# A change to a kernel

A Trainium2 kernel in raw Bass. Each change is traced through the code before it is run; then its result is given, and at the end why.

## The inputs

From the reference program:

~~~python
D_MODEL = 1024
BATCH = 1
SEQ = 1024
DEPTH = 1
CHUNK = 64
Q_BLOCK = 128
FOX_HEAD_DIM = 64
FOX_WIDTH = D_MODEL // 2
FOX_HEADS = FOX_WIDTH // FOX_HEAD_DIM
MLSTM_HEAD_DIM = 128
MLSTM_WIDTH = D_MODEL - FOX_WIDTH
MLSTM_HEADS = MLSTM_WIDTH // MLSTM_HEAD_DIM
MIX_WIDTH = FOX_WIDTH + MLSTM_WIDTH
CONV_WIDTH = 4
D_FF = 2816
N_MOD = 9
EPS = 1e-6
IN_SIZES = (FOX_WIDTH, FOX_WIDTH, FOX_WIDTH, FOX_HEADS,
            MLSTM_WIDTH, MLSTM_WIDTH, MLSTM_WIDTH, MLSTM_WIDTH, MLSTM_HEADS, MLSTM_HEADS)
IN_COLS = sum(IN_SIZES)
kernel_name = 'hymba_fox_mlstm_macaron_adaln'
_drawn_inputs = setup_inputs
def setup_inputs(seed: int = 0) -> dict:
    key = jax.random.key(seed)
    ks = jax.random.split(key, 20)
    f32 = jnp.float32
    def dense(k, shape, fan_in):
        return jax.random.normal(k, shape, f32) * fan_in ** -0.5
    def small(k, shape, s=0.02):
        return jax.random.normal(k, shape, f32) * s
    L = DEPTH
    return {
        'x': jax.random.normal(ks[0], (BATCH, SEQ, D_MODEL), f32),
        'c': jax.random.normal(ks[1], (BATCH, D_MODEL), f32),
        'w_ada': dense(ks[2], (L, D_MODEL, N_MOD * D_MODEL), D_MODEL),
        'b_ada': small(ks[3], (L, N_MOD * D_MODEL)),
        'w_ffn1_in': dense(ks[4], (L, D_MODEL, 2 * D_FF), D_MODEL),
        'w_ffn1_out': dense(ks[5], (L, D_FF, D_MODEL), D_FF),
        'w_mix_in': dense(ks[6], (L, D_MODEL, IN_COLS), D_MODEL),
        'b_fox_f': jnp.linspace(1.0, 5.0, FOX_HEADS, dtype=f32)[None] + small(ks[7], (L, FOX_HEADS), 0.1),
        'b_m_i': small(ks[8], (L, MLSTM_HEADS), 0.1),
        'b_m_f': jnp.linspace(3.0, 6.0, MLSTM_HEADS, dtype=f32)[None] + small(ks[9], (L, MLSTM_HEADS), 0.1),
        'w_conv': dense(ks[10], (L, CONV_WIDTH, 2 * MLSTM_WIDTH), CONV_WIDTH),
        'b_conv': small(ks[11], (L, 2 * MLSTM_WIDTH)),
        'g_mhn': 1.0 + small(ks[12], (L, MLSTM_WIDTH)),
        'w_mix_out': dense(ks[13], (L, MIX_WIDTH, D_MODEL), MIX_WIDTH),
        'w_ffn2_in': dense(ks[14], (L, D_MODEL, 2 * D_FF), D_MODEL),
        'w_ffn2_out': dense(ks[15], (L, D_FF, D_MODEL), D_FF),
        'g_final': 1.0 + small(ks[16], (D_MODEL,)),
    }
def setup_inputs(seed=0):
    import zlib
    import numpy as np
    out = dict(_drawn_inputs(seed))
    spreads = {}
    factors = {'b_m_i': 64.0, 'b_conv': 8.0, 'g_mhn': 24.86, 'g_final': 2.836}
    for name, (base, spread) in spreads.items():
        noise = np.random.default_rng([zlib.crc32(name.encode()), seed]).standard_normal(out[name].shape)
        drawn = base * np.exp(spread * noise) if base else spread * noise
        out[name] = jnp.asarray(drawn.astype(out[name].dtype))
    for name, factor in factors.items():
        out[name] = (out[name] * factor).astype(out[name].dtype)
    return out
~~~

## The kernel

This version passes the check below. Parts that the changes do not touch are left out, as marked.

~~~python
from contextlib import ExitStack
import concourse.bass as bass
from concourse import mybir
F32 = mybir.dt.float32
F32R = mybir.dt.float32r
BF16 = mybir.dt.bfloat16
ALU = mybir.AluOpType
ACT = mybir.ActivationFunctionType
AX = mybir.AxisListType
P = 128
BANK = 512
EPS = 1e-6
NEG = -1e30
class Core:
# ... lines 15 to 28 left out
        self.KD = self.D // P
        self.NS = self.S // P
        self.NH = self.S // BANK
        self.ident = self.sb("ident", [P, P])
# ... lines 33 to 36 left out
        self.h_hi = self.sb("h_hi", [P, self.KD, self.S], F32R)
        self.h_lo = self.sb("h_lo", [P, self.KD, self.S], F32R)
        self.bank = ctx.enter_context(nc.psum_tensor("bank", [P, 8, BANK], F32))
# ... lines 40 to 42 left out
    def at(self, name, shape, kb, dt=F32):
        return self.nc.alloc_sbuf_tensor_at(name, shape, dt, offset=self.origin + int(kb * 1024))
# ... lines 45 to 53 left out
    def mod(self, m):
        return self.mod_rows[m * self.D:(m + 1) * self.D].partition_broadcast(P)
class Norm:
    def __init__(self, core, tag, shift, scale1, junk, xn, first_bank, places=None, dve_tiles=(5, 7)):
# ... lines 58 to 72 left out
    def load(self, sp, m):
        sp.dma_start(self.shift, self.c.mod(m)).then_inc(self.loaded, 16)
        sp.dma_start(self.scale1, self.c.mod(m + 1)).then_inc(self.loaded, 16)
# ... lines 76 to 124 left out
    def keep_hi(self, act, t):
        for half in range(2):
            act.wait_ge(self.turned, 2 * t + half + 1)
            act.copy(self._h(self.c.h_hi, t, half), self._turned(t, half)).then_inc(self.hi_done, 1)
# ... lines 129 to 177 left out
class HalvedInput:
# ... lines 179 to 218 left out
    def cut_hi(self, act, op, ready=None):
        for k in range(4):
# ... lines 221 to 224 left out
            act.copy(self.hi(op, k), self.source(op, k)).then_inc(self.hi_done[op], 1)
    def cut_lo(self, eng, op, after=None, ks=range(4)):
# ... lines 227 to 260 left out
class InWeights:
# ... lines 262 to 266 left out
        self.c, self.buf, self.first = core, buf, first
# ... lines 268 to 321 left out
    def cut_hi(self, act, b, m, freed=None):
# ... lines 323 to 327 left out
        if q >= self.R:
            act.wait_ge(freed, q - self.R + 1)
        act.copy(self.hi(q), self.source(b, m)).then_inc(self.hi_done, 1)
# ... lines 331 to 337 left out
        c, KD, D = core, core.KD, core.D
# ... lines 339 to 351 left out
        at = [c.SMALL]
# ... lines 353 to 370 left out
        self.gate = c.at("ffn_gate", [P, D], c.GATE)
# ... lines 372 to 378 left out
class Start:
# ... lines 380 to 411 left out
        KD, D = self.c.KD, self.c.D
# ... lines 413 to 439 left out
    def pool_part(self, pool):
        c = self.c
        pool.memset(c.ident[:, :], 0.0).then_inc(self.ident_zero, 1)
# ... lines 443 to 457 left out
    def act_part(self, act):
        c, KD = self.c, self.c.KD
# ... lines 460 to 462 left out
        for t in range(c.NS + 2):
# ... lines 464 to 475 left out
            if t >= 2:
                act.wait_ge(self.turned, 2 * (t - 2) + 2)
                act.copy(self.hv.tile(t - 2, 1), self._turned_src(t - 2, 1)).then_inc(self.kept_high, 1)
    def pe_part(self, pe):
        c, KD = self.c, self.c.KD
        pe.wait_ge(self.consts, 3)
        pe.wait_ge(self.small_loaded, 32)
        pe.transpose(c.bank[:, 0, 0:(self.M + 1) * KD], self.brow[:, :],
                     c.ident[0:(self.M + 1) * KD, 0:(self.M + 1) * KD]).then_inc(self.b_turned, 1)
# ... lines 485 to 503 left out
        c, KD, D = self.c, self.c.KD, self.c.D
# ... lines 505 to 528 left out
        c, KD = self.c, self.c.KD
# ... lines 530 to 536 left out
        KD = self.c.KD
# ... lines 538 to 544 left out
        KD, r, piece = self.c.KD, 4 * half + k, self.hv.source(("b12", "b22")[half], k)
# ... lines 546 to 572 left out
        at = slice((b - 1) * self.TILES + 2 * self.c.KD, b * self.TILES + 2 * self.c.KD)
# ... lines 574 to 577 left out
        KD = self.c.KD
# ... lines 579 to 592 left out
class FfnOut:
# ... lines 594 to 615 left out
        self.gate_loaded = s("gate_loaded")
# ... lines 617 to 654 left out
        before = self.ORDER[self.ORDER.index(p) - 1] if p != "p7" else "p6"
# ... lines 656 to 660 left out
    def cut_hi(self, act, n):
# ... lines 662 to 665 left out
        act.copy(self.op(self.buf.a_hi, n), self.a_source(n)).then_inc(self.hi_done, 1)
# ... lines 667 to 670 left out
        act.copy(self.op(self.buf.w_hi, n), self.w_source(n)).then_inc(self.hi_done, 1)
# ... lines 672 to 679 left out
        at = self.ORDER.index(p)
# ... lines 681 to 697 left out
    def evict(self, dve, p, i):
        at, d = self.ORDER.index(p), self.TARGET[p][1]
        e = 4 * at + i
        if e == 0:
            dve.wait_ge(self.gate_loaded, 16)
# ... lines 703 to 705 left out
        dve.tensor_tensor(self.buf.tmp[:, e % 2, :], self.c.bank[:, (4 if p in self.X else 0) + i, :],
                          self.buf.gate[:, d * BANK:(d + 1) * BANK], ALU.mult).then_inc(self.evicted, 1)
    def add(self, dve, p, i):
        at, (h, d) = self.ORDER.index(p), self.TARGET[p]
# ... lines 710 to 716 left out
def ffn(core, tag, buf, halved, weights, w_out, spill, x_dram, gate_row, next_mod=None, g_final=None, out=None,
        start_in=None, after=None, lead=None):
    nc, KD, D, NS = core.nc, core.KD, core.D, core.NS
# ... lines 720 to 746 left out
    with nc.Block() as block:
        @block.sync
        def _(sp):
# ... lines 750 to 788 left out
            for n in range(len(fo.items)):
# ... lines 790 to 793 left out
                if n == 4:
                    sp.dma_start(buf.gate[:, :], core.mod(gate_row)).then_inc(fo.gate_loaded, 16)
# ... lines 796 to 850 left out
        def _(act):
            def keep_s1(b, g):
# ... lines 853 to 855 left out
                act.copy(part(g, S1), core.bank[:, g, :]).then_inc(s1_kept, 1)
# ... lines 857 to 912 left out
        def _(dve):
# ... lines 914 to 946 left out
            def hidden(b, i, dst, nth, c_made, done):
                dve.wait_ge(silu_done, 3 * b + nth)
                dve.wait_ge(c_made, 2 * b + 2)
                dve.tensor_tensor(part(1, dst), part(1, dst), part(0, i), ALU.mult).then_inc(done, 1)
# ... lines 951 to 1060 left out
        def _(pe):
            def product(b, m):
# ... lines 1063 to 1082 left out
                for k in range(4):
# ... lines 1084 to 1086 left out
                    h_hi, h_lo = halved.hi(op, k), halved.lo(op, k)
# ... lines 1088 to 1111 left out
class Chain:
    def __init__(self, eng, sem):
        self.eng, self.sem, self.base, self.done, self.per = eng, sem, 0, 0, 0
    def at(self, i):
        if isinstance(i, int) and i == 0:
            self.start, self.per = self.done, 0
        elif self.per == 0:
            self.per = self.done - self.start
        if not (isinstance(i, int) and i == 0):
            self.base, self.done = i * self.per, self.start
    def leave(self, n):
        self.base, self.done = 0, self.start + n * self.per
    def __call__(self, ins):
        ins.then_inc(self.sem, 1)
        self.done += 1
        self.eng.wait_ge(self.sem, self.base + self.done)
class MixerStart:
    def __init__(self, core, w_mix_in, b_fox_f, b_m_i, b_m_f, w_conv, b_conv, g_mhn):
        KD = core.KD
        FH, MH, TAPS = b_fox_f.shape[1], b_m_i.shape[1], w_conv.shape[1]
        NG = FH + 2 * MH
        self.core, self.biases, self.w_conv, self.b_conv, self.g_mhn = (core, (b_fox_f, b_m_i, b_m_f), w_conv,
                                                                        b_conv, g_mhn)
        self.w_in = w_mix_in.rearrange("a (k p) n -> (a p) k n", p=P)
        self.NG, self.FH, self.MH, self.TAPS, self.FW = NG, FH, MH, TAPS, core.D // 2
# ... lines 1137 to 1148 left out
        self.w_lo_done = [s("w_lo_done0"), s("w_lo_done1")]
# ... lines 1150 to 1153 left out
    def w_load(self, sp, slot, c, src):
        if not (isinstance(c, int) and c == 0):
            sp.wait_ge(self.w_lo_done[slot], c)
        dst = self.raw_w[:, slot, :].rearrange("p (k n) -> p k n", n=src.shape[2])
        sp.dma_start(dst, src).then_inc(self.w_loaded[slot], 16)
    def w_cut_hi(self, act, slot, c, freed=None, is_gated=None, dst=None):
        if is_gated is None:
            act.wait_ge(self.w_loaded[slot], c * 16 + 16)
        else:
            act.wait_ge(*is_gated)
        if freed is not None:
            act.wait_ge(*freed)
        dst = self.w_hi[:, slot, :] if dst is None else dst
        act.copy(dst, self.raw_w[:, slot, :]).then_inc(self.w_hi_done[slot], 1)
    def load(self, sp):
        FH, MH, NG, TAPS, FW, w_in = self.FH, self.MH, self.NG, self.TAPS, self.FW, self.w_in
        COL_F = 3 * FW
        COL_MG = COL_F + FH + 4 * (self.core.D - FW)
        with self.core.nc.allow_non_contiguous_dma(reason="16 gate columns"):
            sp.dma_start(self.gw_raw[:, :, 0:FH], w_in[:, :, COL_F:COL_F + FH]).then_inc(self.small_loaded, 16)
            sp.dma_start(self.gw_raw[:, :, FH:NG], w_in[:, :, COL_MG:COL_MG + 2 * MH]).then_inc(self.small_loaded, 16)
# ... lines 1175 to 1178 left out
        for lo, hi, src in ((0, R0, self.w_conv.rearrange("a w (c p) -> (a w c) p", p=P)),
                            (R0, R1, self.b_conv.rearrange("a (c p) -> (a c) p", p=P)),
                            (R1, R1 + MH, self.g_mhn.rearrange("a (c p) -> (a c) p", p=P))):
            sp.dma_start(self.const_rows[lo:hi, :], src).then_inc(self.small_loaded, 16)
        for piece in range(2):
            self.w_load(sp, piece, 0, w_in[:, 2 * piece:2 * piece + 2, 2 * FW:3 * FW])
    def cut_hi(self, act):
        act.wait_ge(self.small_loaded, 16 * 8)
        act.copy(self.gw[:, :, 0, :], self.gw_raw[:, :, :]).then_inc(self.gw_hi_done, 1)
        self.w_cut_hi(act, 0, 0)
        self.w_cut_hi(act, 1, 0)
def mixer(core, ms, w_mix_in, b_fox_f, b_m_i, b_m_f, w_conv, b_conv, g_mhn, w_mix_out,
          gate_row):
    nc, KD, D, S, NS = core.nc, core.KD, core.D, core.S, core.NS
    FH, MH = b_fox_f.shape[1], b_m_i.shape[1]
    FW = D // 2
    HD = FW // FH
    MW = D - FW
    PAIRS = FH // 2
    TAPS = w_conv.shape[1]
# ... lines 1199 to 1201 left out
    NG = FH + 2 * MH
    NR = FH + MH
# ... lines 1204 to 1206 left out
    w_out = w_mix_out.rearrange("a (k p) n -> (a p) k n", p=P)
    gate_rows = nc.dram_tensor("gate_rows", (NR * S,), F32, kind="Internal").ap()
    raw_w, w_hi, w_lo, gw_raw, gw = ms.raw_w, ms.w_hi, ms.w_lo, ms.gw_raw, ms.gw
    gbias, const_rows = ms.gbias, ms.const_rows
    w_loaded, w_hi_done, w_lo_done, w_used = ms.w_loaded, ms.w_hi_done, ms.w_lo_done, ms.w_used
    small_loaded, gw_hi_done = ms.small_loaded, ms.gw_hi_done
    w_load, w_cut_hi = ms.w_load, ms.w_cut_hi
    sb = lambda n, *a: core.sb(f"mx_{n}", *a, ctx=ms.ctx)
    NCONST = (TAPS + 1) * 2 * MH + MH
    consts = sb("consts", [P, NCONST])
    mask_m = sb("mask_m", [P, P])
    m_total = sb("m_total", [P, MH, NS])
    m_cum = sb("m_cum", [P, MH, NS])
    m_b = sb("m_b", [P, MH, NS])
    yT_fox = sb("yT_fox", [P, PAIRS, S])
# ... lines 1222 to 1239 left out
    x_ready, x_kept = s("x_ready"), s("x_kept")
# ... lines 1241 to 1243 left out
    sig_done, sg_done = s("sig_done"), s("sg_done")
    kt_ready, kw_done = s("kt_ready"), s("kw_done")
    qk_ready, sp_done = s("qk_ready"), s("sp_done")
    u_ready, state_done = s("u_ready"), s("state_done")
    spt_ready, spt_kept = s("spt_ready"), s("spt_kept")
    num_ready, inter_kept, o_done = s("num_ready"), s("inter_kept"), s("o_done")
# ... lines 1250 to 1256 stand in the diff
    ident_b = fsb("ident_b", [P, P], BF16)
    v_fox = fsb("v_fox", [P, NS, FW])
    fq_hi, fq_lo = fsb("fq_hi", [P, S], F32R), fsb("fq_lo", [P, S], F32R)
# ... lines 1260 to 1270 left out
    before = esb("before", [P, NS, FH])
# ... lines 1272 to 1284 left out
    yT_ml = core.sb("mx_yT_ml", [P, MH, S], ctx=late)
# ... lines 1286 to 1288 left out
    v_ml = msb("v_ml", [P, NS, MH, V1])
# ... lines 1290 to 1296 left out
    arg = msb("arg", [P, 4, NS])
    mst = msb("mst", [P, NS + 1])
    tiny = msb("tiny", [P, 8, NS])
    sq_junk = msb("sq_junk", [P, P])
# ... lines 1301 to 1306 stand in the diff
    C_V = (0, 0)
    C_F = (2, 2)
    C_MV = (2 + PAIRS, 2 + PAIRS)
    C_M = (4 + PAIRS, 4 + PAIRS)
    C_O = (C_M[0] + MH, C_M[1] + 2 * MH)
    X_PER = 6
    def w_cut_lo(pool, slot, c, hi=None, lo=None):
        hi, lo = (w_hi[:, slot, :], w_lo[:, slot, :]) if hi is None else (hi, lo)
        pool.wait_ge(w_hi_done[slot], c + 1)
        pool.tensor_tensor(lo, raw_w[:, slot, :], hi.bitcast(F32), ALU.subtract).then_inc(w_lo_done[slot], 1)
    def cut_y_lo(eng, k, done):
        src = yT_fox[:, k, :] if k < PAIRS else yT_ml[:, k - PAIRS, :]
        eng.tensor_tensor(core.h_lo[:, k, :], src, core.h_hi[:, k, :].bitcast(F32), ALU.subtract)\
            .then_inc(done, 1)
# ... lines 1321 to 1324 left out
    def token_product(pe, k, t):
        slot, cols = k // 2 % 2, slice(k % 2 * BANK, (k % 2 + 1) * BANK)
        tok = slice(t * P, (t + 1) * P)
        return three(pe, core.bank[:, t, :], core.h_hi[:, k, tok], core.h_lo[:, k, tok],
                     w_hi[:, slot, cols], w_lo[:, slot, cols], k == 0, k == KD - 1)
    def by_token(pe, c, ready, before, done_already=lambda k, t: False):
        for k in range(KD):
            slot = k // 2 % 2
            if k % 2 == 0:
                pe.wait_ge(w_lo_done[slot], c[slot] + k // 4 + 1)
            for t in range(NS):
# ... lines 1336 to 1338 left out
                mm = token_product(pe, k, t)
# ... lines 1340 to 1343 left out
    def by_feature(pe, dst, slot, half):
        tok = slice(half * BANK, (half + 1) * BANK)
        for k in range(KD):
            cols = slice(k * P, (k + 1) * P)
            mm = three(pe, dst, w_hi[:, slot, cols], w_lo[:, slot, cols],
                       core.h_hi[:, k, tok], core.h_lo[:, k, tok], k == 0, k == KD - 1)
# ... lines 1350 to 1361 left out
        at = n % 2 * S if n // 2 % 2 == 0 else 2 * S + n % 2 * (S - P)
# ... lines 1363 to 1366 left out
    with nc.Block() as block:
        @block.sync
        def _(sp):
            for piece in range(2, 4):
                w_load(sp, piece % 2, C_V[0] + piece // 2, w_in[:, 2 * piece:2 * piece + 2, COL_V:COL_V + FW])
            for slot, col in ((0, COL_Q), (1, COL_K)):
                w_load(sp, slot, C_F[slot], w_in[:, :, col:col + P])
# ... lines 1374 to 1376 left out
            def fox_loads(p, first, last):
# ... lines 1378 to 1381 left out
                if not last:
                    for slot, col in ((0, COL_Q), (1, COL_K)):
                        w_load(sp, slot, p + (C_F[slot] + 1), w_in[:, :, bass.ds(p * P + (col + P), P)])
            repeat(sp, PAIRS, fox_loads)
            for piece in range(4):
                w_load(sp, piece % 2, C_MV[0] + piece // 2, w_in[:, 2 * piece:2 * piece + 2, COL_MV:COL_MV + MW])
            def ml_w(h, c, col):
                w_load(sp, min(c, 1), h + C_M[0] if c == 0 else h * 2 + (C_M[1] + c - 1),
                       w_in[:, :, bass.ds(h * P + col, P)])
            def ml_loads(h, first, last):
                if not last:
                    ml_w(h + 1, 0, COL_MK)
                if first:
                    sp.wait_ge(y_done, PAIRS * NS)
# ... lines 1396 to 1399 left out
                if not last:
                    ml_w(h + 1, 1, COL_MQ)
                    ml_w(h + 1, 2, COL_MO)
# ... lines 1403 to 1412 stand in the diff
            pool.wait_ge(gw_hi_done, 1)
            pool.tensor_tensor(gw[:, :, 1, :], gw_raw[:, :, :], gw[:, :, 0, :].bitcast(F32), ALU.subtract)\
                .then_inc(gw_cut, 1)
            w_cut_lo(pool, 0, 0)
# ... lines 1417 to 1423 left out
            pool.tensor_copy(ident_b[:, :], core.ident[:, :]).then_inc(pool_set, 1)
            pool.wait_ge(pool_set, 1)
            for piece in range(1, 4):
                w_cut_lo(pool, piece % 2, C_V[0] + piece // 2)
            w_cut_lo(pool, 0, C_F[0])
            w_cut_lo(pool, 1, C_F[1])
            def fox_cut(p, first, last):
                w_cut_lo(pool, 0, p + (C_F[0] + 1))
                w_cut_lo(pool, 1, p + (C_F[1] + 1))
            repeat(pool, PAIRS, fox_cut)
            for piece in range(2, 4):
                w_cut_lo(pool, piece % 2, C_MV[0] + piece // 2)
            w_cut_lo(pool, 0, C_M[0])
            w_cut_lo(pool, 1, C_M[1])
            w_cut_lo(pool, 1, C_M[1] + 1)
            def ml_cut(h, first, last):
                if not last:
# ... lines 1441 to 1453 stand in the diff
                if not last:
                    w_cut_lo(pool, 1, h * 2 + (C_M[1] + 3))
            repeat(pool, MH, ml_cut)
        @block.scalar
        def _(act):
            link = Chain(act, act_step)
            flat = lambda t: t[:, :, :].rearrange("p k n -> p (k n)")
            for half in range(core.NH):
                act.wait_ge(zrow_ready, half + 1)
                act.copy(zrows[0:2 * NG, half * BANK:(half + 1) * BANK], core.bank[0:2 * NG, 6 + half, :])\
# ... lines 1464 to 1468 left out
            w_cut_hi(act, 0, 1, freed=(w_used[0], 1))
            w_cut_hi(act, 1, 1, freed=(w_used[1], 1))
            w_cut_hi(act, 0, C_F[0], freed=(w_used[0], 2))
            for t in range(0, NS, 2):
                act.wait_ge(v_ready, t + 1)
                act.copy(v_fox[:, t, :], core.bank[:, t, :]).then_inc(v_kept_even, 1)
            w_cut_hi(act, 1, C_F[1], freed=(v_ready, NS))
            def keep_qk(p, g):
# ... lines 1477 to 1480 left out
                else:
                    act.copy(fk_hi[:, half], qk_bank(p, g)).then_inc(fq_kept, 1)
# ... lines 1483 to 1490 left out
            def keep_pt(p, n, first):
# ... lines 1492 to 1495 left out
                act.copy(pt_of(n, 0, w), core.bank[:, 4, 0:w]).then_inc(pt_act, 1)
            def keep_rinv(p, q, first):
# ... lines 1498 to 1500 left out
                act.copy(rinv[:, 2 + q % 2, :], core.bank[:, 6 + q % 2, P:2 * P]).then_inc(rinv_kept, 1)
            def fox_body(p, first, last):
                for q in range(1, NS + 1):
                    if not last and q - 1 in STEP_OF:
                        keep_qk(p + 1, STEP_OF[q - 1])
                    exp_rows(p, 2 * q - 1)
                    if q == 2:
                        w_cut_hi(act, 0, p + (C_F[0] + 1), freed=(fq_ready, p * 4 + 3))
                        w_cut_hi(act, 1, p + (C_F[1] + 1), freed=(fq_ready, p * 4 + 4))
# ... lines 1510 to 1515 left out
                if not last:
                    keep_qk(p + 1, STEP_OF[NS])
                keep_rinv(p, NS - 1, first)
                if not last:
                    exp_rows(p + 1, 0)
            exp_rows(0, 0)
            repeat(act, PAIRS, fox_body)
            w_cut_hi(act, 0, C_MV[0] + 1, freed=(w_used[0], 3))
            w_cut_hi(act, 1, C_MV[1] + 1, freed=(w_used[1], 2))
            w_cut_hi(act, 0, C_M[0], freed=(w_used[0], 4))
            act.wait_ge(y_done, PAIRS * NS)
            for t in range(0, NS, 2):
                act.wait_ge(v_ready, NS + t + 1)
                act.copy(v_ml[:, t, :, 0:P], core.bank[:, t, :].rearrange("p (h v) -> p h v", v=P))\
                    .then_inc(v_kept_even, 1)
            w_cut_hi(act, 1, C_M[1], freed=(v_ready, 2 * NS))
            def keep_x(h, g, first):
                off = (TAPS - 1 if g < 4 else 0) + (g % 2) * BANK
                act.wait_ge(x_ready, h * X_PER + (g + 1))
                if not first and g in (0, 2):
                    act.wait_ge(conv_done, h * 2 + (-1 if g == 0 else 0))
                if not first and g == 4:
                    act.wait_ge(sig_done, h)
                act.copy((pre_k, pre_q, mo)[g // 2][:, off:off + BANK], core.bank[:, g % 4, :])\
                    .then_inc(x_kept, 1)
            for g in range(4):
                keep_x(0, g, True)
            w_cut_hi(act, 1, C_M[1] + 1, freed=(x_ready, 4))
            def ml_body(h, first, last):
                link.at(h)
                bias = lambda c: consts[:, bass.ds(h + (TAPS * 2 * MH + c), 1)]
                if not last:
                    w_cut_hi(act, 0, h + (C_M[0] + 1), freed=(x_ready, h * X_PER + 2))
                keep_x(h, 4, first)
                for i, buf in ((1, mkT[:, 0:S]), (0, mqT[:, :])):
                    act.wait_ge(conv_done, h * 2 + (2 - i))
                    act.activation(buf, buf, ACT.Silu, bias=bias(i * MH)).then_inc(silu_done, 1)
                keep_x(h, 5, first)
                if not last:
                    w_cut_hi(act, 1, h * 2 + (C_M[1] + 2), freed=(x_ready, h * X_PER + 6))
                if not first:
                    act.wait_ge(ybt_kept, h * 2)
# ... lines 1558 to 1563 stand in the diff
                act.wait_ge(args_done, h + 1)
                act.activation(arg[:, :, :], arg[:, :, :], ACT.Exp).then_inc(weights_done, 1)
                act.activation(dec[:, :], dec[:, :], ACT.Exp).then_inc(weights_done, 1)
                if not last:
                    keep_x(h + 1, 0, False)
                    keep_x(h + 1, 1, False)
                for half in range(2):
                    act.wait_ge(spt_ready, h * 2 + 2)
                    act.copy(dec[:, half * BANK:(half + 1) * BANK], core.bank[:, (7, 4)[half], :])\
                        .then_inc(spt_kept, 1)
# ... lines 1574 to 1580 stand in the diff
                    act.mul(o_all[:, j, :], core.bank[:, (6, 4, 6)[r], jj * V1:(jj + 1) * V1],
                            arg[:, 2, j:j + 1]).then_inc(inter_kept, 1)
                for j in range(NS):
                    act.wait_ge(o_done, h * 3 + (j // 3 + 1))
# ... lines 1585 to 1594 stand in the diff
            repeat(act, MH, ml_body)
        @block.vector
        def _(dve):
# ... lines 1598 to 1625 left out
            link(dve.tensor_tensor(rows_in[:, FH:NR, :], gates(z, FH, FH + MH), gates(cum_in, FH + MH, NG),
                                   ALU.subtract))
            link(dve.tensor_copy(m_b[:, :, :], rows_in[:, FH:NR, :]))
            link(dve.tensor_copy(m_total[:, :, :], gates(total, FH + MH, NG)))
            dve.tensor_copy(m_cum[:, :, :], gates(cum_in, FH + MH, NG)).then_inc(rows_ready, 1)
# ... lines 1631 to 1668 left out
            def normalise(p, q):
                dve.wait_ge(rinv_kept, p * NS + (q + 1))
                i = BLOCK[2 * q]
                dve.tensor_tensor(yT_fox[:, bass.ds(p, 1), i * P:(i + 1) * P].rearrange("p a s -> p (a s)"),
                                  core.bank[:, 6 + q % 2, 0:P], rinv[:, 2 + q % 2, :], ALU.mult).then_inc(y_done, 1)
            def fox_body(p, first, last):
                link.at(p)
                for q in range(1, NS + 1):
                    if not last and q - 1 in STEP_OF:
# ... lines 1678 to 1687 left out
                if not last:
                    cut_qk(p + 1, STEP_OF[NS])
                normalise(p, NS - 1)
                if not last:
# ... lines 1692 to 1695 left out
            repeat(dve, PAIRS, fox_body)
            link.leave(PAIRS)
            dve.wait_ge(y_done, PAIRS * NS)
# ... lines 1699 to 1701 left out
            link(dve.memset(mst[:, 0:1], 0.0))
            for t in range(1, NS, 2):
                dve.wait_ge(v_ready, NS + t + 1)
# ... lines 1705 to 1714 stand in the diff
                    dve.wait_ge(num_ready, h * 3)
                for i, src, dst in ((1, pre_k, mkT[:, 0:S]), (0, pre_q, mqT[:, :])):
                    dve.wait_ge(x_kept, h * X_PER + (4 - 2 * i))
                    for w in range(TAPS):
                        tap = consts[:, bass.ds(h + (w * 2 * MH + i * MH), 1)]
# ... lines 1720 to 1744 left out
                dve.wait_ge(sig_done, h + 1)
                dve.tensor_scalar(sg[:, :], sg[:, :], consts[:, bass.ds(h + (TAPS + 1) * 2 * MH, 1)], None,
# ... lines 1747 to 1767 left out
                for r in range(3):
                    j0, j1 = 3 * r, min(3 * r + 3, NS)
                    dve.wait_ge(inter_kept, h * NS + j1)
                    dve.tensor_tensor(o_all[:, j0:j1, :], o_all[:, j0:j1, :],
                                      core.bank[:, (5, 7, 5)[r], 0:(j1 - j0) * V1]
                                      .rearrange("p (c v) -> p c v", v=V1), ALU.add).then_inc(o_done, 1)
                den = o_all[:, :, P:V1].rearrange("p c v -> p (c v)")
# ... lines 1775 to 1784 left out
                link(dve.tensor_tensor(tiny[:, 6, :], tiny[:, 5, :], tiny[:, 2, :], ALU.mult))
                for half in range(2):
                    c4 = slice(4 * half, 4 * half + 4)
# ... lines 1788 to 1795 stand in the diff
                    dve.tensor_tensor(yT_ml[:, bass.ds(h, 1), cols].rearrange("p a s -> p (a s)"),
                                      core.bank[:, (7, 4)[half], :], sg[:, cols], ALU.mult)\
                        .then_inc(ybt_kept, 1)
            repeat(dve, MH, ml_body)
        @block.tensor
        def _(pe):
            pe.wait_ge(small_loaded, 16 * 8)
            pe.transpose(core.bank[:, 1, 0:NCONST], const_rows[:, :], core.ident[0:NCONST, 0:NCONST])\
                .then_inc(const_turned, 1)
            pe.wait_ge(gw_cut, 1)
            for half in range(core.NH):
                tok = slice(half * BANK, (half + 1) * BANK)
                for k in range(KD):
                    pe.matmul(core.bank[0:2 * NG, 6 + half, :], gw[:, k, :, :].rearrange("p a n -> p (a n)"),
                              core.h_hi[:, k, tok], start=(k == 0), stop=False)
# ... lines 1811 to 1813 left out
            for t in range(NS):
                if t % 4 == 0:
                    pe.wait_ge(zrow_kept, t // 4 + 1)
                mm = pe.transpose(core.bank[:, 5, t * 2 * NG:(t + 1) * 2 * NG], zrows[0:2 * NG, t * P:(t + 1) * P],
                                  core.ident[0:2 * NG, 0:2 * NG])
# ... lines 1819 to 1833 left out
            def project_qk(p, g):
                if g % 2:
                    pe.wait_ge(w_lo_done[g // 2], p + (C_F[g // 2] + 1))
# ... lines 1837 to 1840 left out
            pe.transpose(core.bank[0:NR * NS, 6, 0:P], rows_in[:, :, :].rearrange("p r t -> p (r t)"),
                         core.ident[:, :]).then_inc(rows_turned, 1)
# ... lines 1843 to 1864 left out
            def turn_prob(p, n, first):
# ... lines 1866 to 1873 left out
                for j in range(i + 1):
                    mm = pe.transpose(core.bank[:, 4 + j // 4, (j % 4) * P:(j % 4 + 1) * P],
                                      prob[:, n % RP, j * P:(j + 1) * P], core.ident[:, :])
                mm.then_inc(pt_ready, 1)
            def values(p, q, first):
# ... lines 1879 to 1889 left out
                pe.matmul(bank[:, P:2 * P], rinv[:, q % 2, :], core.ident[:, :], start=True, stop=True)\
                    .then_inc(pv_ready, 1)
            def fox_body(p, first, last):
                for q in range(1, NS + 1):
# ... lines 1894 to 1899 left out
                    if q < NS and q in STEP_OF and not last:
# ... lines 1901 to 1905 left out
                if not last:
# ... lines 1907 to 1909 left out
                if not last:
                    scores(p + 1, 0, False)
            scores(0, 0, True)
            for p in range(PAIRS):
                fox_body(p, p == 0, p == PAIRS - 1)
            def mv_waits(k, t):
                if k == 0 and t in (0, 4):
                    if t == 0:
                        pe.wait_ge(logit_done, PAIRS * PER)
                    else:
                        pe.wait_ge(y_done, PAIRS * NS)
            by_token(pe, C_MV, v_ready, mv_waits)
            def project(h, g):
                slot = min(g // 2, 1)
                if g % 2 == 0:
                    pe.wait_ge(w_lo_done[slot], h * 2 + (C_M[1] + g // 2) if slot else h + (C_M[0] + 1))
                if g >= 4:
                    pe.wait_ge(x_kept, h * X_PER + (g - 3))
                elif not (isinstance(h, int) and h == 0):
                    pe.wait_ge(x_kept, h * X_PER - (g == 0))
                by_feature(pe, core.bank[:, g % 4, :], slot, g % 2).then_inc(x_ready, 1)
            pe.wait_ge(v_kept_even, NS)
# ... lines 1932 to 1940 stand in the diff
                pe.wait_ge(silu_done, h * 2 + 2)
                if not first:
                    pe.wait_ge(ybt_kept, h * 2)
                for j in range(NS):
                    mm = pe.transpose(core.bank[:, 4 + j // 4, c_of(j % 4)], mkT[:, c_of(j)], core.ident[:, :])
                    if j % 4 == 3:
                        mm.then_inc(kt_ready, 1)
                for j in range(NS):
                    mm = pe.matmul(core.bank[:, 6 + j // 4, c_of(j % 4)], mqT[:, c_of(j)], mkT[:, c_of(j)],
                                   start=True, stop=True)
                    if j % 4 == 3:
# ... lines 1952 to 1957 stand in the diff
                    if j == 6:
                        pe.wait_ge(sp_done, h * 2 + 1)
                    mm = pe.matmul(core.bank[:, 4 + j // 3, (j % 3) * V1:(j % 3 + 1) * V1], kw_c[:, c_of(j)],
# ... lines 1961 to 1966 left out
                for j in range(NS):
                    mm = pe.transpose(core.bank[:, (7, 4)[j // 4], c_of(j % 4)], dec[:, c_of(j)],
                                      core.ident[:, :])
                    if j % 4 == 3:
# ... lines 1971 to 1976 stand in the diff
                    if r == 0:
                        pe.wait_ge(spt_kept, h * 2 + 2)
                    if r == 2:
                        pe.wait_ge(o_done, h * 3 + 1)
                    for j in range(3 * r, min(3 * r + 3, NS)):
                        cols = slice((j % 3) * V1, (j % 3 + 1) * V1)
                        pe.matmul(core.bank[:, num_b, cols], dec[:, c_of(j)],
                                  v_ml[:, j, bass.ds(h, 1), :].rearrange("p a v -> p (a v)"),
                                  start=True, stop=True)
                        mm = pe.matmul(core.bank[:, int_b, cols], mqT[:, c_of(j)], states[:, j, :],
                                       start=True, stop=True)
                    mm.then_inc(num_ready, 1)
# ... lines 1989 to 2007 stand in the diff
class OutProjection:
    def __init__(self, core, ms, halved, weights, kept, w_mix_out, x_spill, next_mod):
        self.c, self.ms, self.hv, self.weights, self.x_spill, self.next_mod = core, ms, halved, weights, x_spill, next_mod
        self.yT_fox, self.yT_ml, self.gate, self.C_O = kept
        self.w_out = w_mix_out.rearrange("a (k p) n -> (a p) k n", p=P)
# ... lines 2013 to 2017 left out
        self.gated, self.y_hi, self.y_lo = s("gated"), s("y_hi"), s("y_lo")
# ... lines 2019 to 2025 left out
    def at(self, n):
        return n % 2, self.C_O[n % 2] + n // 2
    def sync(self, sp):
        ms, NS = self.ms, self.c.NS
        for n in range(2, 8):
            dh, piece = n // 4, n % 4
            ms.w_load(sp, *self.at(n), self.w_out[:, 2 * piece:2 * piece + 2, dh * BANK:(dh + 1) * BANK])
        self.norm.load(sp, self.next_mod)
        sp.wait_ge(self.ready, NS)
        for slot in range(2):
            sp.wait_ge(ms.w_lo_done[slot], self.C_O[slot] + 4)
# ... lines 2037 to 2040 left out
        sp.wait_ge(self.norm.turned, 2 * NS)
    def wait_stored(self, eng):
        for sem in self.stored:
# ... lines 2044 to 2050 stand in the diff
            pool.tensor_tensor(lo, ms.raw_w[:, slot, :], hi.bitcast(F32), ALU.subtract)\
                .then_inc(ms.w_lo_done[slot], 1)
        for t in range(NS):
            norm.inverse(pool, t)
# ... lines 2055 to 2067 left out
    def scalar(self, act, keep_s1):
        ms, norm, NS, KD = self.ms, self.norm, self.c.NS, self.c.KD
        for k in range(KD // 2, KD):
            act.copy(self.c.h_hi[:, k, :], self.yT_ml[:, k - KD // 2, :]).then_inc(self.y_hi, 1)
        for n, freed in ((2, (ms.w_used[0], 5)), (3, (ms.w_used[1], 3))):
            ms.w_cut_hi(act, *self.at(n), freed=freed, is_gated=(self.gated, n - 1))
        for n in range(4, 8):
            ms.w_cut_hi(act, *self.at(n), is_gated=(self.gated, n - 1), dst=self.out_w(n)[0])
# ... lines 2076 to 2093 left out
    def vector(self, dve):
        norm, NS, KD = self.norm, self.c.NS, self.c.KD
        for k in range(KD // 2, KD):
            dve.wait_ge(self.y_hi, k - KD // 2 + 1)
            dve.tensor_tensor(self.c.h_lo[:, k, :], self.yT_ml[:, k - KD // 2, :], self.c.h_hi[:, k, :].bitcast(F32),
                              ALU.subtract).then_inc(self.y_lo, 1)
        for n in range(2, 8):
            gate_out(self.ms, dve, self.gate, n, self.C_O).then_inc(self.gated, 1)
# ... lines 2102 to 2116 left out
    def three(self, pe, dst, k, t, w_hi, w_lo):
        c, tok = self.c, slice(t * P, (t + 1) * P)
        pe.matmul(dst, c.h_hi[:, k, tok], w_hi, start=(k == 0), stop=False)
        pe.matmul(dst, c.h_hi[:, k, tok], w_lo, start=False, stop=False)
        return pe.matmul(dst, c.h_lo[:, k, tok], w_hi, start=False, stop=(k == c.KD - 1))
    def tensor(self, pe, product):
        c, ms, NS, KD = self.c, self.ms, self.c.NS, self.c.KD
        for k in range(KD):
            slot = k // 2 % 2
# ... lines 2126 to 2132 stand in the diff
                cols = slice(k % 2 * BANK, (k % 2 + 1) * BANK)
                mm = self.three(pe, c.bank[:, t, :], k, t, ms.w_hi[:, slot, cols], ms.w_lo[:, slot, cols])
                if k == KD - 1:
                    mm.then_inc(self.ready, 1)
            if k % 2 and k < KD - 1:
                mm.then_inc(ms.w_used[slot], 1)
        for t in range(NS + 2):
            if t < NS:
                if t == 0:
                    for slot in range(2):
                        pe.wait_ge(ms.w_lo_done[slot], self.C_O[slot] + 4)
# ... lines 2144 to 2155 left out
        NS, norm, made = self.c.NS, self.norm, self.hv.made
# ... lines 2157 to 2164 left out
def gate_out(ms, eng, gate, n, C_O):
    slot, c, dh = n % 2, C_O[n % 2] + n // 2, n // 4
    eng.wait_ge(ms.w_loaded[slot], 16 * (c + 1))
    piece = ms.raw_w[:, slot, :].rearrange("p (k n) -> p k n", k=2)
    cols = gate[:, dh * BANK:(dh + 1) * BANK]
    return eng.tensor_tensor(piece, piece, cols.unsqueeze(1).to_broadcast([P, 2, BANK]), ALU.mult)
def program(nc, x, c, w_ada, b_ada, w_ffn1_in, w_ffn1_out, w_mix_in, b_fox_f, b_m_i, b_m_f,
            w_conv, b_conv, g_mhn, w_mix_out, w_ffn2_in, w_ffn2_out, g_final, out):
    with ExitStack() as ctx:
        core = Core(nc, ctx, x)
# ... lines 2175 to 2180 left out
        ms = MixerStart(core, w_mix_in, b_fox_f, b_m_i, b_m_f, w_conv, b_conv, g_mhn)
        ffn(core, "f1", buf, halved, ffn1_weights, w_ffn1_out, hidden, x[0], 2, next_mod=3,
            start_in=(x, c, w_ada, b_ada), after=ms)
        core.end_part()
        kept = mixer(core, ms, w_mix_in, b_fox_f, b_m_i, b_m_f, w_conv, b_conv, g_mhn, w_mix_out, 5)
        core.end_part()
        lead = OutProjection(core, ms, halved, ffn2_weights, kept, w_mix_out, x_spill, 6)
# ... lines 2188 to 2205 left out
~~~

## The check

Each version is built for the chip and then run in the instruction-level simulator with its race detector on. The run must end, and the outputs must be finite and agree with the reference within bounds. A version can fail by a data race, a semaphore race, a deadlock, NaN or inf, wrong values, a read of memory that it has not written, or a refusal by the build. The simulator fills memory that was never written with NaN and refuses most reads of bytes that still belong to an earlier tile.

## Change 1, to the kernel above

~~~diff
--- before.py
+++ after.py
@@ -1250,7 +1250,7 @@
     sq_done, var_done, rpow_done = s("sq_done"), s("var_done"), s("rpow_done")
     yb_done, ybt_ready, ybt_kept = s("yb_done"), s("ybt_ready"), s("ybt_kept")
     gate_loaded, gated = s("gate_loaded"), s("gated_pool")
-    y_hi, y_lo_pool, y_lo = s("y_hi"), s("y_lo_pool"), s("y_lo")
+    y_hi, y_lo_pool = s("y_hi"), s("y_lo_pool")
     fox = ExitStack()
     fsb = lambda n, *a: core.sb(f"mx_{n}", *a, ctx=fox)
     mask_f = fsb("mask_f", [P, P], BF16)
@@ -1301,6 +1301,7 @@
     ml.close()
     late.close()
     gate = mo
+    gate_0 = core.at("mx_gate_0", [P, BANK], 204.375)
     states = mkT[:, :].rearrange("p (c v) -> p c v", v=V1)
     o_all = kw[:, :].rearrange("p (c v) -> p c v", v=V1)
     kw_c = kw[:, 0:S]
@@ -1403,10 +1404,11 @@
             for c, col in ((0, COL_MK), (1, COL_MQ), (2, COL_MO)):
                 ml_w(0, c, col)
             repeat(sp, MH, ml_loads)
+            sp.dma_start(gate_0[:, :], core.mod(gate_row)[:, 0:BANK]).then_inc(gate_loaded, 16)
+            for n in range(2):
+                w_load(sp, n, C_O[n], w_out[:, 2 * n:2 * n + 2, 0:BANK])
             sp.wait_ge(sig_done, MH)
             sp.dma_start(gate[:, :], core.mod(gate_row)).then_inc(gate_loaded, 16)
-            for n in range(2):
-                w_load(sp, n, C_O[n], w_out[:, 2 * n:2 * n + 2, 0:BANK])
         @block.gpsimd
         def _(pool):
             link = Chain(pool, pool_step)
@@ -1441,13 +1443,17 @@
                     w_cut_lo(pool, 0, h + (C_M[0] + 1))
                     w_cut_lo(pool, 1, h * 2 + (C_M[1] + 2))
                 else:
+                    pool.wait_ge(gate_loaded, 16)
+                    gate_out(ms, pool, gate_0, 0, C_O).then_inc(gated, 1)
+                    w_cut_lo(pool, 0, C_O[0])
                     for k in range(2):
                         pool.wait_ge(y_hi, k + 1)
                         cut_y_lo(pool, k, y_lo_pool)
-                    pool.wait_ge(gate_loaded, 16)
-                    for n in range(2):
-                        gate_out(ms, pool, gate, n, C_O).then_inc(gated, 1)
-                    w_cut_lo(pool, 0, C_O[0])
+                    gate_out(ms, pool, gate_0, 1, C_O).then_inc(gated, 1)
+                    w_cut_lo(pool, 1, C_O[1])
+                    for k in range(2, PAIRS):
+                        pool.wait_ge(y_hi, k + 1)
+                        cut_y_lo(pool, k, y_lo_pool)
                 pool.wait_ge(var_done, h + 1)
                 pool.tensor_tensor(tiny[:, 5, :], tiny[:, 4, :], core.neg_half[:, :], ALU.pow)\
                     .then_inc(rpow_done, 1)
@@ -1558,6 +1564,7 @@
                 act.wait_ge(x_kept, h * X_PER + X_PER)
                 act.activation(sg[:, :], mo[:, :], ACT.Sigmoid).then_inc(sig_done, 1)
                 if last:
+                    w_cut_hi(act, 0, C_O[0], freed=(x_ready, h * X_PER + 4), is_gated=(gated, 1))
                     act.wait_ge(x_ready, MH * X_PER)
                     for k in range(2):
                         act.copy(core.h_hi[:, k, :], yT_fox[:, k, :]).then_inc(y_hi, 1)
@@ -1574,7 +1581,9 @@
                 if not last:
                     keep_x(h + 1, 2, False)
                 if last:
-                    w_cut_hi(act, 0, C_O[0], freed=(x_ready, MH * X_PER), is_gated=(gated, 1))
+                    w_cut_hi(act, 1, C_O[1], freed=(x_ready, MH * X_PER), is_gated=(gated, 2))
+                    for k in range(2, PAIRS):
+                        act.copy(core.h_hi[:, k, :], yT_fox[:, k, :]).then_inc(y_hi, 1)
                 for j in range(NS):
                     r, jj = j // 3, j % 3
                     act.wait_ge(num_ready, h * 3 + (r + 1))
@@ -1585,10 +1594,6 @@
                     link(act.activation(sq_junk[:, :], o_all[:, j, 0:P], ACT.Square,
                                         accum_out=tiny[:, 0, j:j + 1]))
                 act.activation(sq_junk[:, 0:NS], tiny[:, 0, :], ACT.Copy).then_inc(sq_done, 1)
-                if last:
-                    w_cut_hi(act, 1, C_O[1], freed=(x_ready, MH * X_PER), is_gated=(gated, 2))
-                    for k in range(2, PAIRS):
-                        act.copy(core.h_hi[:, k, :], yT_fox[:, k, :]).then_inc(y_hi, 1)
                 if not last:
                     keep_x(h + 1, 3, False)
                     w_cut_hi(act, 1, h * 2 + (C_M[1] + 3), freed=(x_ready, h * X_PER + (X_PER + 4)))
@@ -1705,10 +1710,6 @@
                 dve.tensor_copy(v_ml[:, t, :, 0:P], core.bank[:, t, :].rearrange("p (h v) -> p h v", v=P))\
                     .then_inc(v_kept_odd, 1)
             chunks = lambda t: t.rearrange("p (c s) -> p c s", s=P)
-            def cut_y(ks):
-                for k in ks:
-                    dve.wait_ge(y_hi, k + 1)
-                    cut_y_lo(dve, k, y_lo)
             def ml_body(h, first, last):
                 link.at(h)
                 if not first:
@@ -1788,8 +1789,6 @@
                     dve.tensor_tensor(o_all[:, c4, 0:P], o_all[:, c4, 0:P],
                                       tiny[:, 6, c4].unsqueeze(2).to_broadcast([P, 4, P]), ALU.mult)\
                         .then_inc(yb_done, 1)
-                if last:
-                    cut_y(range(2, PAIRS))
                 for half in range(2):
                     dve.wait_ge(ybt_ready, h * 2 + (half + 1))
                     cols = slice(half * BANK, (half + 1) * BANK)
@@ -1932,9 +1931,25 @@
             pe.wait_ge(v_kept_odd, NS)
             for g in range(4):
                 project(0, g)
+            def turn_out(done):
+                for j in range(NS):
+                    if j % 4 == 0:
+                        pe.wait_ge(yb_done, done + (j // 4 + 1))
+                    mm = pe.transpose(core.bank[:, (7, 4)[j // 4], j % 4 * P:(j % 4 + 1) * P], o_all[:, j, 0:P],
+                                      core.ident[:, :])
+                    if j % 4 == 3:
+                        mm.then_inc(ybt_ready, 1)
+            def out_fox(k):
+                if k % 2 == 0:
+                    pe.wait_ge(w_lo_done[k // 2], C_O[k // 2] + 1)
+                pe.wait_ge(y_lo_pool, k + 1)
+                for t in range(NS // 2):
+                    token_product(pe, k, t)
             def ml_body(h, first, last):
                 c_of = lambda j: slice(j * P, (j + 1) * P)
                 project(h, 4)
+                if not first:
+                    turn_out(h * 2 - 2)
                 project(h, 5)
                 if not last:
                     project(h + 1, 0)
@@ -1952,6 +1967,10 @@
                         mm.then_inc(qk_ready, 1)
                 if not last:
                     project(h + 1, 1)
+                else:
+                    pe.wait_ge(x_kept, MH * X_PER)
+                    out_fox(0)
+                    out_fox(1)
                 for j in range(NS - 1):
                     if j in (0, 3):
                         pe.wait_ge(kw_done, h * 2 + 2)
@@ -1971,6 +1990,8 @@
                         mm.then_inc(spt_ready, 1)
                 if not last:
                     project(h + 1, 2)
+                else:
+                    out_fox(2)
                 pe.wait_ge(state_done, h * NS + NS)
                 for r in range(3):
                     num_b, int_b = ((5, 6), (7, 4), (5, 6))[r]
@@ -1989,19 +2010,8 @@
                 if not last:
                     project(h + 1, 3)
                 else:
-                    pe.wait_ge(x_kept, MH * X_PER)
-                    pe.wait_ge(w_lo_done[0], C_O[0] + 1)
-                    for k in range(2):
-                        pe.wait_ge(y_lo_pool, k + 1)
-                        for t in range(NS // 2):
-                            token_product(pe, k, t)
-                for j in range(NS):
-                    if j % 4 == 0:
-                        pe.wait_ge(yb_done, h * 2 + (j // 4 + 1))
-                    mm = pe.transpose(core.bank[:, (7, 4)[j // 4], c_of(j % 4)], o_all[:, j, 0:P],
-                                      core.ident[:, :])
-                    if j % 4 == 3:
-                        mm.then_inc(ybt_ready, 1)
+                    out_fox(3)
+                    turn_out(h * 2)
             repeat(pe, MH, ml_body)
     ms.close()
     return yT_fox, yT_ml, gate, C_O
@@ -2044,7 +2054,7 @@
             eng.wait_ge(sem, 64)
     def gpsimd(self, pool):
         ms, norm, weights, NS = self.ms, self.norm, self.weights, self.c.NS
-        for n in range(1, 8):
+        for n in range(2, 8):
             slot, c = self.at(n)
             hi, lo = self.out_w(n) if n >= 4 else (ms.w_hi[:, slot, :], ms.w_lo[:, slot, :])
             pool.wait_ge(ms.w_hi_done[slot], c + 1)
@@ -2126,7 +2136,7 @@
             if k % 2 == 0:
                 pe.wait_ge(ms.w_lo_done[slot], self.C_O[slot] + k // 4 + 1)
             for t in range(NS):
-                if k < 2 and t < NS // 2:
+                if k < KD // 2 and t < NS // 2:
                     continue
                 if t == 0 and k >= KD // 2:
                     pe.wait_ge(self.y_lo, k - KD // 2 + 1)
~~~

### Trace

1. Hunks in order.
- Semaphore `y_lo` of the mixer is dropped.
- `gate_0`, [P, 512] fp32 (2 KiB a partition), is placed at 204.375 KiB.
- SP: `gate_0` is loaded on `gate_loaded`, then the two `C_O` loads. After `sig_done` the full `gate` (in `mo`) is loaded, also on `gate_loaded`.
- Pool, last head: gate piece 0, cut it, y-lo 0 and 1, gate piece 1, cut it, y-lo 2 and 3.
- ACT: piece 0 is cut high after the sigmoid. Piece 1 and h_hi 2, 3 are cut after `spt_kept`.
- DVE: `cut_y` is removed.
- PE: `turn_out` (banks 7, 4) moves into the next body. `out_fox(k)` (banks 0 to 3) is spread over the last body.
- OutProjection: Pool starts at n=2; PE skips t<4 for all k<4.

2. The removed `y_lo`. Its writer was `cut_y(range(2, PAIRS))` and the printed mixer has no remaining use. The lo cuts for k=2, 3 now come from Pool through `cut_y_lo(pool, k, y_lo_pool)`, and `out_fox` waits `pe.wait_ge(y_lo_pool, k + 1)`. PAIRS is 4, so counts 1 to 4 all exist. OutProjection's `self.y_lo` is another object. This is sound.

3. Space and lifetime of `gate_0`. It covers 204.375 to 206.375 KiB past `origin`. The value of `origin` and the other fixed places are left out, so neither the limit nor an overlap can be totalled. The 2 KiB row does hold BANK fp32, and `gate_out` for n=0, 1 has dh=0, reading columns 0:512, inside the tile.

4. Does the last body deadlock? With MH=4, h=3, PE runs project(3,4), `turn_out(4)`, project(3,5), the turns and scores, then `x_kept` 24 and `out_fox(0)`. That waits `w_lo_done[0]` at C_O[0]+1.
Pool needs `gate_loaded` 16, `w_loaded[0]`, then ACT's cut. ACT issues it after the sigmoid with `x_ready` 22, project(3,3) of body 2. ACT then copies h_hi 0 and 1 after `x_ready` 24 and Pool cuts y-lo 0 and 1. All of that precedes any need for the spt turns.
Pool gates piece 1 (`gated` 2). ACT cuts it after `spt_ready`, which PE reaches after out_fox(1). PE then waits in out_fox(2) on `w_lo_done[1]`, C_O[1]+1, which ACT and Pool deliver without PE. The values come next and ACT waits `num_ready` only after its copies. No cycle appears.

5. `turn_out` in a middle body, h=1. DVE in body 0 waits `ybt_ready` 1 and 2. PE first does project(1,4), needing `x_kept` 7 (keep_x(1,0), already done in ACT's body 0) and `w_lo_done[1]` at C_M[1]+4. The cut with index C_M[1]+3 is Pool's tail of body 0, after `rpow_done`, with ACT's high cut after `sq_done`. DVE reaches `yb_done` before needing the turns. `turn_out(0)` waits `yb_done` 1 and 2. Banks 4 and 5 are then reused behind `pe.wait_ge(ybt_kept, h * 2)`, so the turned data are drained. The last head calls `turn_out(6)` itself.

6. PSUM in the last body. out_fox(0) starts banks 0 to 3 after `x_kept` 24, so ACT has copied every projection out. Nothing printed after it in this block uses banks 0 to 3; the turns, states and values are in 4 to 7. Each bank has one open group, k=0 carrying start, as the Trainium skill's PSUM page requires. OutProjection adds k=0..3 for t=4..7 with start at k=0, and for t<4 continues from k=4. Each product is counted once.

7. h_hi rows. ACT overwrites h_hi 0 and 1 after `x_ready` 24, and 2 and 3 later, when no projection reads them. `w_hi[0]` waits `x_ready` 22, the last K use (project(3,1) on slot 0 is earlier). `w_hi[1]` waits 24, after project(3,5). Both hold.

8. `gate_loaded`. Two DMAs now add to it: `sp.dma_start(gate_0[:, :], ...).then_inc(gate_loaded, 16)` and `sp.dma_start(gate[:, :], ...).then_inc(gate_loaded, 16)`. The only printed wait is `pool.wait_ge(gate_loaded, 16)`. Can the second DMA's increments take part in meeting that wait?
Between the two SP issues stand `w_load`'s waits and `sp.wait_ge(sig_done, MH)`. The w_load waits ask for Pool's C_O[0] and C_O[1] low cuts, the last being body 2's tail cut, before Pool's wait in body 3. `sig_done` 4 comes from ACT's sigmoid, whose inputs are `x_kept` and earlier bodies. ACT meets `gated` only on the next line, after that increment. So SP may issue the second DMA with neither the first complete nor Pool past its wait.

9. Does queue order close it? Both go out on SP. The DMA page of the Trainium skill says completion is not FIFO per issuing engine, and that two DMAs in flight sharing a semaphore let early increments of one fill the other's count. A HWDGE DMA may even add 16-k at once. Here both span 128 partitions, so each engine posts one increment: eight engines finishing both give 16 with other rows of `gate_0` absent. No line orders them, so the suspicion stands: the count of 16 does not identify the first load.

10. Who waits for the second load? Before, Pool's 16 covered the full `gate`. Now no printed line waits for 32, and an unseen unchanged wait at 32 would have hung when only 16 was ever added. OutProjection's DVE reads `self.gate` in `gate_out(self.ms, dve, self.gate, n, self.C_O)`, whose only wait is `w_loaded[slot]`. `gate_loaded` is not in `kept`. Unless the block's end or `end_part`, left out, waits for DMA completion, the mixer leaves this load unawaited.

11. OutProjection counts. Pool's range(2, 8) follows the two cuts already made in the mixer, so `w_lo_done[1]` stands at C_O[1]+1 when n=3's `w_load` waits for it. Counts to C_O+4 are kept.

12. Weighing. Queues, banks and counts close. Two faults remain, both from `gate_loaded`: the wait for 16 that either of two unordered DMAs can help meet, and the never-awaited full gate. The first rests entirely on printed lines and is met earlier, in the last head; the second lies past a barrier whose body is unseen. The likely forecast is a semaphore race on `gate_loaded`, with a data race on `gate` as the alternative.

Verdict before the run: it fails with a semaphore race (chance of passing: 13 in 100).

### Result

The version failed with a semaphore race.

~~~text
SemaphoreRace: SP (I-7883) increments semaphore 184:mx_gate_loaded from 16 to 32 and is not ordered after Pool (I-7979)'s wait for it >= 16, which can be met by SP (I-7877) (incremented it to 16) and also by this update: on hardware the wait may pass after either.
~~~

## Trying a fix

Steps 8 and 9 found this race: SP I-7877 loads `gate_0` (16), SP I-7883 loads `gate` (32), and Pool I-7979 waits for 16 on semaphore 184. Here each load gets its own semaphore, and step 10's unawaited `gate` gets a wait before SP issues OutProjection's loads.

~~~diff
--- before.py
+++ after.py
@@ -1251,4 +1251,5 @@
     yb_done, ybt_ready, ybt_kept = s("yb_done"), s("ybt_ready"), s("ybt_kept")
     gate_loaded, gated = s("gate_loaded"), s("gated_pool")
+    gate_0_loaded = s("gate_0_loaded")
     y_hi, y_lo_pool = s("y_hi"), s("y_lo_pool")
     fox = ExitStack()
@@ -1405,9 +1406,10 @@
                 ml_w(0, c, col)
             repeat(sp, MH, ml_loads)
-            sp.dma_start(gate_0[:, :], core.mod(gate_row)[:, 0:BANK]).then_inc(gate_loaded, 16)
+            sp.dma_start(gate_0[:, :], core.mod(gate_row)[:, 0:BANK]).then_inc(gate_0_loaded, 16)
             for n in range(2):
                 w_load(sp, n, C_O[n], w_out[:, 2 * n:2 * n + 2, 0:BANK])
             sp.wait_ge(sig_done, MH)
             sp.dma_start(gate[:, :], core.mod(gate_row)).then_inc(gate_loaded, 16)
+            sp.wait_ge(gate_loaded, 16)
         @block.gpsimd
         def _(pool):
@@ -1444,5 +1446,5 @@
                     w_cut_lo(pool, 1, h * 2 + (C_M[1] + 2))
                 else:
-                    pool.wait_ge(gate_loaded, 16)
+                    pool.wait_ge(gate_0_loaded, 16)
                     gate_out(ms, pool, gate_0, 0, C_O).then_inc(gated, 1)
                     w_cut_lo(pool, 0, C_O[0])
~~~

Pool's 16 can now come only from `gate_0`. SP waits for `gate` before it issues OutProjection's loads, and DVE's `w_loaded` waits carry that order to its reads. The new semaphore takes the place of the removed `y_lo`, and the SP wait closes no cycle because the DMA is already issued. The main risk is an overlap of `gate_0` at 204.375 KiB, which left-out places could hide. Counts and banks otherwise close, so passing is likely. Chance of passing: 84 in 100.

The patched version passed the check.

The pass confirms that the race on `gate_loaded` is gone. The patch cures it: Pool's wait for 16 now counts `gate_0` alone, and all of the change is kept. SP now also waits for `gate` at the end of its block. No run tested that added wait alone, so the need for it is not proven. The overlap that the forecast feared at 204.375 KiB did not show in the check; the patched version was not run on a chip.

## Why change 1 failed

The message is a case of this rule: an update ordered neither after a wait nor after the increments which that wait counted must not be able to help meet it. Before the change one load alone, the full `gate`, added to `gate_loaded`, so its 16 could mean nothing else.

A chip could be harmed (not run): the DMA page of the Trainium skill says that two in-flight DMAs sharing a semaphore can fill the count before the earlier has landed. Pool could then multiply by a partly stale `gate_0`.

The trace in hindsight. Steps 8 and 9 decided it, and they hold. One false step: step 7 calls `x_ready` 22 "the last K use". The last K projection is project(3,1), which makes `x_ready` 20; 22 is project(3,3), on slot 1, so the conclusion holds with room to spare.

Step 10's second fault, the unawaited `gate`, was never reported: the failing run stopped at the semaphore race, and the patched version already has the wait. In the failing version that fault rested on the left-out `end_part`. Step 3's space doubt rested on left-out lines; the patched version keeps `gate_0` there and passes.

To carry over. When a change adds a second DMA to a semaphore whose waiter still asks for the first one's count alone, check that the second is issued only after that wait has passed or after the first has completed, or give it a semaphore of its own; issue order on the same queue does not settle it.
